# A change to a kernel

A Trainium2 kernel in raw Bass. Each change is traced through the code before it is run; then its result is given, and at the end why.

## The inputs

From the reference program:

~~~python
D_MODEL = 1024
BATCH = 1
SEQ = 2048
DEPTH = 1
CHUNK = 64
POOL_WIDTH = D_MODEL // 2
N_POOL_GROUPS = 4
POOL_GROUP = POOL_WIDTH // N_POOL_GROUPS
POOL_WINDOWS = (2, 4, 8, 16)
CONV_WIDTH = D_MODEL // 2
CONV_K = 3
N_BRANCHES = 2
N_EXPERTS = 64
TOP_K = 8
EXPERT_HIDDEN = 256
SHARED_HIDDEN = 256
ROUTED_SCALE = 2.5
ROW_BLOCK = 128
EPS = 1e-6
IN_COLS = POOL_WIDTH + 3 * CONV_WIDTH + N_BRANCHES * D_MODEL
kernel_name = "hybrid_pool_shortconv_moe_block"
_drawn_inputs = setup_inputs
def setup_inputs(seed: int = 0) -> dict:
    key = jax.random.key(seed)
    ks = jax.random.split(key, 24)
    f32 = jnp.float32
    nrm = lambda k, shape, fan_in: jax.random.normal(k, shape, f32) * (fan_in ** -0.5)
    d = D_MODEL
    return {
        "x": jax.random.normal(ks[0], (BATCH, SEQ, d), f32),
        "g_mix": 1.0 + 0.05 * jax.random.normal(ks[1], (d,), f32),
        "w_in": nrm(ks[2], (d, IN_COLS), d),
        "b_gate": 0.05 * jax.random.normal(ks[3], (N_BRANCHES * d,), f32),
        "w_pool_group": nrm(ks[4], (N_POOL_GROUPS, POOL_GROUP, POOL_GROUP), POOL_GROUP),
        "pool_scale": 1.0 + 0.1 * jax.random.normal(ks[5], (POOL_WIDTH,), f32),
        "w_pool_out": nrm(ks[6], (POOL_WIDTH, d), POOL_WIDTH),
        "conv_w": nrm(ks[7], (CONV_K, CONV_WIDTH), CONV_K),
        "w_conv_out": nrm(ks[8], (CONV_WIDTH, d), CONV_WIDTH),
        "w_o": nrm(ks[9], (d, d), d),
        "g_ffn": 1.0 + 0.05 * jax.random.normal(ks[10], (d,), f32),
        "w_router": nrm(ks[11], (d, N_EXPERTS), d),
        "router_bias": 0.01 * jax.random.normal(ks[12], (N_EXPERTS,), f32),
        "e_gate": nrm(ks[13], (N_EXPERTS, d, EXPERT_HIDDEN), d),
        "e_up": nrm(ks[14], (N_EXPERTS, d, EXPERT_HIDDEN), d),
        "e_down": nrm(ks[15], (N_EXPERTS, EXPERT_HIDDEN, d), EXPERT_HIDDEN),
        "s_gate": nrm(ks[16], (d, SHARED_HIDDEN), d),
        "s_up": nrm(ks[17], (d, SHARED_HIDDEN), d),
        "s_down": nrm(ks[18], (SHARED_HIDDEN, d), SHARED_HIDDEN),
        "g_final": 1.0 + 0.05 * jax.random.normal(ks[19], (d,), f32),
    }
def setup_inputs(seed=0):
    import zlib
    import numpy as np
    out = dict(_drawn_inputs(seed))
    spreads = {}
    factors = {}
    for name, (base, spread) in spreads.items():
        noise = np.random.default_rng([zlib.crc32(name.encode()), seed]).standard_normal(out[name].shape)
        drawn = base * np.exp(spread * noise) if base else spread * noise
        out[name] = __import__('jax').numpy.asarray(drawn.astype(out[name].dtype))
    for name, factor in factors.items():
        out[name] = (out[name] * factor).astype(out[name].dtype)
    return out
~~~

## The kernel

This version passes the check below. Parts that the changes do not touch are left out, as marked.

~~~python
# ... lines 1 to 4 stand in the diff
F32 = mybir.dt.float32
F32R = mybir.dt.float32r
BF16 = mybir.dt.bfloat16
I32 = mybir.dt.int32
U32 = mybir.dt.uint32
ALU = mybir.AluOpType
ACT = mybir.ActivationFunctionType
AX = mybir.AxisListType
P = 128
D = 1024
S = 2048
KD = D // P
T = 512
NCH = S // T
TT = T // P
NT = S // P
G = 4
# ... lines 22 to 24 left out
UNITS = 48
MERGE0, BACK0 = 4 * G, 4 * G + 3 * MT
NE = 64
TOPK = 8
H = 256
# ... lines 30 to 41 stand in the diff
    eng.wait_ge(sem, value)
def carry(eng, marks):
    eng.sem_inc(marks[eng.engine.name], 1)
def ds1(i):
    return bass.ds(i, 1)
# ... lines 47 to 50 left out
def build(nc, x, units, wgroup, pool_scale, conv_w, b_gate, g_mix, g_ffn, g_final, w_router,
# ... lines 52 to 75 stand in the diff
        ident = sb("eye", [P, P])
        tri = sb("triangle", [P, P])
        ones = sb("ones", [P, P])
# ... lines 79 to 88 left out
        wg = sb("wg", [P, G, P])
        wgh = sb("wgh", [P, G, P], F32R)
        wgl = sb("wgl", [P, G, P], F32R)
        raw = sb("raw", [P, 2, D])
# ... lines 93 to 106 left out
        h2 = sb("h2", [P, D])
        h2t = sb("h2t", [P, KD, P])
# ... lines 109 to 118 left out
        cv = sb("cv", [P, 2 + T])
# ... lines 120 to 125 left out
        biased = sb("biased", [P, NE])
        top = sb("top", [P, TOPK])
        idx = sb("idx", [P, TOPK], U32)
        idxf = sb("idxf", [P, TOPK])
        hot = sb("hot", [P, TOPK, NE])
        hotx = win[1][:, 0:TOPK * NE].rearrange("p (k e) -> p k e", k=TOPK)
# ... lines 132 to 158 stand in the diff
        ps_t8 = ps_t[:, :, :].rearrange("p b (k t) -> p (b k) t", t=P)
        ps_a = ctx.enter_context(nc.psum_tensor("ps_a", [P, 512], F32))
# ... lines 161 to 164 left out
        dram_set = sem("dram_set")
# ... lines 166 to 210 left out
        tab_a = sem("tab_a")
# ... lines 212 to 219 stand in the diff
            return bank.rearrange("p (k t) -> p k t", t=P)
# ... lines 221 to 228 left out
        def _(sp):
# ... lines 230 to 237 left out
            for i in range(2):
                sp.dma_start(x2[:, i:i + 1, :], x_chunks[0][:, i:i + 1, :]).then_inc(first_in[i], 16)
                if i == 0:
                    sp.dma_start(gmix[:, :], g_mix).then_inc(gmix_in, 16)
# ... lines 242 to 277 left out
        def _(pool):
# ... lines 279 to 306 left out
            nc.gpsimd.iota(blank[:, :, 0], pattern=[[1, P]], base=S, channel_multiplier=0)
            nc.gpsimd.memset(blank[:, :, 1], 0)
# ... lines 309 to 314 stand in the diff
            carry(pool, marks)
            pool.dma_start(acc[S:S + P, :], h2[:, :]).then_inc(dram_set, 16)
            pool.dma_start(lists[SHARED_LIST * ROWS:, :].rearrange("(p r) two -> p r two", p=P),
                           shared_list[:, :, :]).then_inc(dram_set, 16)
            at = 0
            while at < SHARED_LIST * ROWS:
                parts = min(P, (SHARED_LIST * ROWS - at) // P)
                rows = lists[at:at + parts * P, :].rearrange("(p r) two -> p r two", p=parts)
                last = at + parts * P == SHARED_LIST * ROWS
                pool.dma_start(rows, blank[0:parts, :, :]).then_inc(list_out if last else dram_set, 16)
# ... lines 325 to 330 stand in the diff
                    x_load(c * TT + (TT + 2 + i), i % 2)
            prep(0)
            pool.wait_ge(dram_set, SETS)
# ... lines 334 to 356 left out
            pool.wait_ge(list_out, 16 * TOPK * NT + 16)
# ... lines 358 to 363 stand in the diff
                nc.tensor.matmul(out_, sl, vh, start=first, stop=False)
                nc.tensor.matmul(out_, sh, vl, start=False, stop=False)
                return nc.tensor.matmul(out_, sh, vh, start=False, stop=last)
            def unit(u, k, out_):
                pe.wait_ge(unit_ready, u + 1)
                s = k % 2
                for kd in range(KD):
                    last = three(out_, uh[s][:, kd, :], ul[s][:, kd, :], hh[:, kd, :], hl[:, kd, :],
                                 kd == 0, kd == KD - 1)
                last.then_inc(unit_done, 1)
            def group(c, g):
                pe.wait_ge(pooled_split, c * G + g + 1)
                wait(pe, a_split, c * G + g)
# ... lines 377 to 380 left out
            def turn_x(n, s):
                pe.wait_ge(x_normed, n + 1)
                wait(pe, x_split, n)
# ... lines 384 to 523 left out
            pe.sem_inc(logits_done, 1)
            pe.sem_inc(ranked, 1)
            pe.wait_ge(ident_in_sb, 16)
            for i in range(TT):
                pe.wait_ge(x_normed, i + 1)
                wait(pe, x_split, i - 1)
# ... lines 530 to 532 left out
                last.then_inc(x_turned, 1)
# ... lines 534 to 542 left out
            pe.wait_ge(tab_a, 1)
            nc.tensor.matmul(banks[0][0:NE, 0:1], over[:, 0:NE], nblk[:, :], start=True, stop=True).then_inc(tab_b, 1)
            pe.wait_ge(tab_c, 1)
# ... lines 546 to 551 stand in the diff
                return nc.scalar.activation(dst, src, ACT.Copy, **kw)
            def split_hi(u, k):
# ... lines 554 to 556 left out
                wait(act, unit_done, u - 1)
                copy(uh[s][:, :, :].rearrange("p k n -> p (k n)"), raw[:, s, :]).then_inc(unit_hi, 1)
            def split_next(base, k):
                u = base + k + 2
                if not isinstance(u, int):
                    act.wait_ge(raw_in[k % 2], 8 * base + 16 * (k // 2 + 2))
# ... lines 563 to 567 left out
            def x_high(n, tok):
                act.wait_ge(x_turned, n + 1)
                copy(hh[:, :, tok], ps_t8[:, :, :]).then_inc(x_hi, 1)
            def y_square(i, added, col=YCOL):
                act.wait_ge(x2_added, added)
# ... lines 573 to 698 left out
        def _(dve):
# ... lines 700 to 964 left out
            V.tensor_copy(nblk_i[:, :], total[:, :])
            dve.drain()
# ... lines 967 to 973 stand in the diff
# ... lines 974 to 982 left out
            V.tensor_scalar(over[:, :], iota_j[:, :], bend[:, 0:1], None, ALU.is_ge).then_inc(tab_c, 1)
            dve.wait_ge(tab_d, 1)
            eid_ps, first_ps = banks[1][0:1, 0:NB], banks[2][0:1, 0:NB]
            V.tensor_copy(table[:, 0:NB], eid_ps)
            V.tensor_copy(eid_f[:, :], eid_ps)
# ... lines 988 to 1023 stand in the diff
        hid = sb("hid", [P, H])
# ... lines 1025 to 1045 stand in the diff
        xs_split = sem("xs_split")
# ... lines 1047 to 1053 left out
        y_ready = sem("y_ready")
        y_out = [sem(f"y_out{s}") for s in range(2)]
        acc_in = [sem(f"acc_in{s}") for s in range(2)]
        z_added = sem("z_added")
        z_mean = sem("z_mean")
        z_rstd = sem("z_rstd")
        z_normed = sem("z_normed")
# ... lines 1061 to 1084 stand in the diff
                    src = experts[e] if isinstance(e, int) else experts[ds1(e % (NE + 1))].rearrange(
# ... lines 1086 to 1156 stand in the diff
            n = pairs(pool)
# ... lines 1158 to 1170 stand in the diff
                pool.wait_ge(z_mean, t + 1)
                carry(pool, marks)
# ... lines 1173 to 1176 left out
                at = out_tiles[t] if isinstance(t, int) else out_tiles[ds1(t)].rearrange(
                    "a p d -> p (a d)")
                pool.dma_start(at, y[s][:, :]).then_inc(y_out[s], 16)
            with pool.Fori(0, SHARED_PAIRS) as m:
# ... lines 1181 to 1188 stand in the diff
            for t in (NT - 2, NT - 1):
                finish(t, t % 2)
            last = n + SHARED_PAIRS
# ... lines 1192 to 1198 stand in the diff
            def three(out_, sh, sl, vh, vl, first, last):
# ... lines 1200 to 1226 stand in the diff
                        last = three(ps_gu[s][:, :], xh[s][:, kd, :], xl[s][:, kd, :],
                                     ph_[:, b * 512:(b + 1) * 512], pl_[:, b * 512:(b + 1) * 512],
                                     kd == 0, kd == KD - 1)
# ... lines 1230 to 1245 stand in the diff
            def turn_hidden(j):
                pe.wait_ge(hid_ready, j + 1)
                wait(pe, hid_split, j)
                for kk in range(2):
                    last = nc.tensor.transpose(ps_h[:, kk, :], hid[:, kk * P:(kk + 1) * P], ident[:, :])
                last.then_inc(hid_turned, 1)
# ... lines 1252 to 1281 stand in the diff
            i = n + SHARED_PAIRS
            down(i * 2, 0, NE, NT - 2)
# ... lines 1284 to 1286 left out
        def _(act):
            def copy(dst, src, **kw):
                return nc.scalar.activation(dst, src, ACT.Copy, **kw)
            def pieces_hi(e, lo, hi, j):
                if lo < KP:
                    wait(act, gu_done, j)
                if hi > KP:
                    act.wait_ge(down_done, j + 1)
                for p in range(lo, hi):
                    act.wait_ge(piece_in[p], (e + 1) * 16)
                    at = (e % 2) * PIECES + p
                    dst = wh[:, at, :] if isinstance(at, int) else wh[:, ds1(at), :].rearrange(
                        "q a f -> q (a f)")
                    copy(dst, raw[:, p, :]).then_inc(piece_hi, 1)
# ... lines 1301 to 1307 stand in the diff
                nc.scalar.activation(sg[:, :], ps_gu[s][:, 0:H], ACT.Sigmoid).then_inc(gate_sig, 1)
            def hidden_high(j, s):
# ... lines 1310 to 1329 stand in the diff
                    j = i * 2 + d
# ... lines 1331 to 1345 stand in the diff
                                     accum_out=mean[:, s:s + 1]).then_inc(z_mean, 1)
            with act.Fori(0, SHARED_PAIRS) as m:
# ... lines 1348 to 1360 left out
        def _(dve):
            V = nc.vector
            def pieces_lo(e, lo, hi):
                for p in range(lo, hi):
                    dve.wait_ge(piece_hi, e * PIECES + (p + 1))
                    at = (e % 2) * PIECES + p
# ... lines 1367 to 1375 stand in the diff
                wait(dve, hid_turned, j)
                V.tensor_tensor(hid[:, :], ps_gu[s][:, 0:H], sg[:, :], ALU.mult)
# ... lines 1378 to 1380 left out
            def hidden_low(j, s):
# ... lines 1382 to 1395 stand in the diff
                for d in (1, 2):
                    j = i * 2 + d
# ... lines 1398 to 1413 stand in the diff
                                       in1=gfin[:, :], op0=ALU.mult, op1=ALU.mult
                                       ).then_inc(z_normed, 1)
            with dve.Fori(0, SHARED_PAIRS) as m:
                i = m + n
                for d in (1, 2):
                    s = d % 2
# ... lines 1420 to 1434 stand in the diff
    a = {k: np.asarray(v) for k, v in locals().items()}
    rows = lambda v: np.ascontiguousarray(np.broadcast_to(v.reshape(1, -1), (P, v.size)))
    slices = lambda w: w.reshape(-1, P, w.shape[1]).transpose(1, 0, 2)
# ... lines 1438 to 1441 left out
    units = []
# ... lines 1443 to 1447 left out
    wo = slices(a["w_o"])
    for h in range(2):
# ... lines 1450 to 1457 stand in the diff
    for e in range(NE):
        experts[e] = expert(a["e_gate"][e], a["e_up"][e], a["e_down"][e])
    t = np.arange(HALO)
    inv = np.stack([1.0 / np.minimum(t + 1, w) for w in WINDOWS]).astype(np.float32)
    iotas = np.zeros((3, P, NB), np.float32)
    iotas[0] = 1.0
# ... lines 1464 to 1493 left out
~~~

## The check

Each version is built for the chip and then run in the instruction-level simulator with its race detector on. The run must end, and the outputs must be finite and agree with the reference within bounds. A version can fail by a data race, a semaphore race, a deadlock, NaN or inf, wrong values, a read of memory that it has not written, or a refusal by the build. The simulator fills memory that was never written with NaN and refuses most reads of bytes that still belong to an earlier tile.

## Change 1, to the kernel above

~~~diff
--- before.py
+++ after.py
@@ -1,4 +1,5 @@
 from contextlib import ExitStack
+from typing import NamedTuple
 import numpy as np
 import concourse.bass as bass
 from concourse import mybir
@@ -30,12 +31,19 @@
 SCALE = 2.5
 EPS = 1e-6
 SHARED_BLOCKS = S // P
-NBMAX = S * TOPK // P + NE
-NB = NBMAX + SHARED_BLOCKS + 4
+NBMAX = S * TOPK // P + 2 * NE - 8
+NB = NBMAX + SHARED_BLOCKS + 8
+NBT = (NB + P - 1) // P
+Q = 4
+DQ = D // Q
 ROWS = S
 LISTS = NE + 2
 SHARED_LIST = NE + 1
 PIECES = 6
+class Slots(NamedTuple):
+    quarters: object
+    token: object
+    weight: object
 def wait(eng, sem, value):
     if isinstance(value, int) and value <= 0:
         return
@@ -52,24 +60,29 @@
           router_bias, experts, inv_count, ident, tri, iotas, out):
     acc = nc.dram_tensor("acc", [S + P, D], F32, kind="Internal").ap()
     h2_dram = nc.dram_tensor("h2_dram", [S + P, D], F32, kind="Internal").ap()
+    acc_odd = nc.dram_tensor("acc_odd", [S + P, D], F32, kind="Internal").ap()
     lists = nc.dram_tensor("lists", [LISTS * ROWS, 2], I32, kind="Internal").ap()
     with ExitStack() as ctx:
         def sem(name):
             return ctx.enter_context(nc.semaphore(name))
         marks = {n: sem(f"mark_{n}") for n in ("Pool", "PE", "DVE", "SP", "Activation")}
-        table = ctx.enter_context(nc.sbuf_tensor("table", [1, 3 * NB + 2], I32))
+        table = ctx.enter_context(nc.sbuf_tensor("table", [1, 2 * NB + 2], I32))
+        slots = Slots(ctx.enter_context(nc.sbuf_tensor("slot_quarters", [P, NB, Q], I32)),
+                      ctx.enter_context(nc.sbuf_tensor("slot_token", [P, NB], F32)),
+                      ctx.enter_context(nc.sbuf_tensor("slot_weight", [P, NB], F32)))
         expert_raw = ctx.enter_context(nc.sbuf_tensor("expert_raw", [P, PIECES, D], F32))
         piece_in = [sem(f"piece_in{p}") for p in range(PIECES)]
-        route(nc, sem, marks, table, expert_raw, piece_in, experts, acc, h2_dram, lists, x, units, wgroup, pool_scale, conv_w, b_gate,
-              g_mix, g_ffn, w_router, router_bias, inv_count, ident, tri, iotas)
-        mixture(nc, sem, marks, table, expert_raw, piece_in, acc, h2_dram, lists, experts, ident,
+        route(nc, sem, marks, table, slots, expert_raw, piece_in, experts, acc, acc_odd, h2_dram, lists, x, units,
+              wgroup, pool_scale, conv_w, b_gate, g_mix, g_ffn, w_router, router_bias, inv_count, ident, tri, iotas)
+        mixture(nc, sem, marks, table, slots, expert_raw, piece_in, (acc, acc_odd), h2_dram, experts, ident,
                 g_final, out)
-def route(nc, sem, marks, table, expert_raw, piece_in, experts, acc, h2_dram, lists, x, units, wgroup, pool_scale, conv_w, b_gate,
-          g_mix, g_ffn, w_router, router_bias, inv_count, ident_in, tri_in, iotas):
+def route(nc, sem, marks, table, slots, expert_raw, piece_in, experts, acc, acc_odd, h2_dram, lists, x, units,
+          wgroup, pool_scale, conv_w, b_gate, g_mix, g_ffn, w_router, router_bias, inv_count, ident_in, tri_in, iotas):
     x_tiles = x.rearrange("(n p) d -> n p d", p=P)
     acc_chunks = acc[0:S, :].rearrange("(c i p) d -> c p i d", p=P, i=TT)
     x_chunks = x.rearrange("(c i p) d -> c p i d", p=P, i=TT)
     h2_tiles = h2_dram.rearrange("(n p) d -> n p d", p=P)
+    list_blocks = lists.rearrange("(b p) two -> b (p two)", p=P)
     with ExitStack() as ctx:
         def sb(name, shape, dt=F32):
             return ctx.enter_context(nc.sbuf_tensor(name, shape, dt))
@@ -132,27 +145,32 @@
         mask = sb("mask", [P, NE])
         w8 = sb("w8", [P, TOPK])
         den = sb("den", [P, 1])
-        rank = sb("rank", [P, NE])
+        rank = biased[:, :]
         r8 = sb("r8", [P, TOPK])
         taken = sb("taken", [P, NE])
         total = sb("total", [NE, 1])
         tokid = sb("tokid", [P, NT], I32)
         pay = sb("pay", [P, TOPK, 2], I32)
         dest = sb("dest", [P, TOPK], I32)
-        tail_pay = sb("tail_pay", [P, TT, TOPK, 2], I32)
-        tail_dest = sb("tail_dest", [P, TT, TOPK], I32)
-        blank = sb("blank", [P, P, 2], I32)
-        shared_list = sb("shared_list", [P, S // P, 2], I32)
+        tail_pay = wg[:, 3, 0:2 * TT * TOPK].bitcast(I32).rearrange("p (i k two) -> p i k two", i=TT, two=2)
+        tail_dest = wg[:, 3, 2 * TT * TOPK:3 * TT * TOPK].bitcast(I32).rearrange("p (i k) -> p i k", i=TT)
+        blank = hot[:, 0:4, :].bitcast(I32).rearrange("p k (b two) -> p (k b) two", two=2)
+        shared_list = hot[:, 4, 0:2 * (S // P)].bitcast(I32).rearrange("p (b two) -> p b two", two=2)
         nblk_i = sb("nblk_i", [NE, 1], I32)
         nblk = sb("nblk", [NE, 1])
         bend = sb("bend", [NE, 1])
-        over = sb("over", [NE, NB])
-        eid_f = sb("eid_f", [1, NB])
-        bst_f = sb("bst_f", [1, NB])
-        row_f = sb("row_f", [1, NB])
-        first_f = sb("first_f", [1, NB])
+        over = h2t[0:NE, :, :].rearrange("e k t -> e (k t)")[:, 0:NB]
+        eid_f, bst_f = (raw[0:1, 1, NBT * P + k * NB:NBT * P + (k + 1) * NB] for k in range(2))
+        row_f = wg[0:1, :, :].rearrange("p g t -> p (g t)")[:, 0:NB]
+        first_f = cv[0:1, 0:NB]
         end_i = sb("end_i", [NE, 1], I32)
         odd = sb("odd", [NE, 1])
+        spread = h2t[:, KD - Q:KD, :]
+        row_i = sb("row_i", [P, NBT], I32)
+        block_list = raw[:, 0, 0:NBT * 2 * P].bitcast(I32).rearrange("p (t w) -> p t w", t=NBT)
+        block_tok = raw[:, 1, 0:NBT * P].rearrange("p (t w) -> p t w", t=NBT)
+        part_i = sb("part_i", [P, 1], I32)
+        quarter = sb("quarter", [P, 1])
         banks = [ctx.enter_context(nc.psum_tensor(f"bank{b}", [P, 512], F32)) for b in range(4)]
         ps_t = ctx.enter_context(nc.psum_tensor("ps_t", [P, 2, 512], F32))
         proj = [ps_t[:, 0, :], ps_t[:, 1, :]]
@@ -212,8 +230,16 @@
         tab_b = sem("tab_b")
         tab_c = sem("tab_c")
         tab_d = sem("tab_d")
+        rows_known = sem("rows_known")
+        rows_turned = sem("rows_turned")
+        rows_ready = sem("rows_ready")
+        block_in = [sem(f"block_in{t}") for t in range(NBT)]
+        tok_float = sem("tok_float")
+        tok_turned = sem("tok_turned")
+        tok_ready = sem("tok_ready")
+        tok_spread = sem("tok_spread")
         NCONST = 16 * 12
-        SETS = 16 * 10
+        SETS = 16 * (10 + S // P + 1)
         TAIL_HALVES = [(0, 0), (1, 0), (2, 0), (0, 1), (1, 1), (2, 1), (3, 0), (3, 1)]
         def first_turned(i, half):
             bank = (proj[half] if i % 2 == 0 else banks[half][:, :])
@@ -309,6 +335,7 @@
             nc.gpsimd.iota(shared_list[:, :, 0], pattern=[[1, S // P]], base=0,
                            channel_multiplier=S // P)
             nc.gpsimd.memset(shared_list[:, :, :].bitcast(F32)[:, :, 1], 1.0)
+            nc.gpsimd.iota(part_i[:, :], pattern=[[0, 1]], base=0, channel_multiplier=1)
             nc.gpsimd.iota(tokid[:, :], pattern=[[P, NT]], base=0, channel_multiplier=1
                            ).then_inc(rows_made, 1)
             pool.wait_ge(rows_made, 1)
@@ -325,6 +352,8 @@
                 at += parts * P
             x_norm(TT, TT)
             x_load(TT + 1, 1)
+            for i in range(0, S + P, P):
+                pool.dma_start(acc_odd[i:i + P, :], h2[:, :]).then_inc(dram_set, 16)
             def prep(c):
                 for i in range(TT):
                     x_norm(c * TT + (TT + 1 + i), i + 1)
@@ -358,6 +387,13 @@
             for s in range(2):
                 pool.wait_ge(x_in[s], 16 * (NCH * TT // 2 - 1))
             carry(pool, marks)
+            pool.wait_ge(rows_ready, 1)
+            carry(pool, marks)
+            for t in range(NBT):
+                w = min(P, NB - t * P)
+                nc.gpsimd.indirect_dma_start(
+                    block_list[0:w, t, :], None, list_blocks,
+                    bass.IndirectOffsetOnAxis(ap=row_i[0:w, t:t + 1], axis=0)).then_inc(block_in[t], 16)
         @block.tensor
         def _(pe):
             def three(out_, sh, sl, vh, vl, first, last):
@@ -546,6 +582,26 @@
             nc.tensor.matmul(banks[1][0:1, 0:NB], ones[0:NE, 0:1], over[:, :], start=True, stop=True)
             nc.tensor.matmul(banks[2][0:1, 0:NB], nblk[:, 0:1], over[:, :], start=True, stop=True
                              ).then_inc(tab_d, 1)
+            pe.wait_ge(rows_known, 1)
+            for t in range(NBT):
+                w = min(P, NB - t * P)
+                last = nc.tensor.matmul(banks[3][0:w, t:t + 1], row_f[0:1, t * P:t * P + w], ones[0:1, 0:1],
+                                        start=True, stop=True)
+            last.then_inc(rows_turned, 1)
+            pe.wait_ge(tok_float, 1)
+            for t in range(NBT):
+                w = min(P, NB - t * P)
+                pe.wait_ge(block_in[t], 16)
+                nc.tensor.transpose(proj[0][:, t * P:t * P + w], block_tok[0:w, t, :], ident[0:w, 0:w])
+                last = nc.tensor.transpose(proj[1][:, t * P:t * P + w],
+                                           block_list[0:w, t, :].bitcast(F32).rearrange(
+                                               "b (p two) -> b p two", two=2)[:, :, 1], ident[0:w, 0:w])
+            last.then_inc(tok_turned, 1)
+            pe.wait_ge(tok_ready, 1)
+            for g in range(Q):
+                last = nc.tensor.matmul(banks[g][:, 0:NB], spread[:, g, :], slots.token[:, :],
+                                        start=True, stop=True)
+            last.then_inc(tok_spread, 1)
         @block.scalar
         def _(act):
             def copy(dst, src, **kw):
@@ -967,7 +1023,7 @@
             V.tensor_scalar(nblk_i[:, :], nblk_i[:, :], 7, None, ALU.logical_shift_right)
             V.tensor_tensor(over[:, 0:NE], tri[0:NE, 0:NE], ident[0:NE, 0:NE], ALU.add)
             dve.drain()
-            V.tensor_scalar(nblk[:, :], nblk_i[:, :], 1, None, ALU.max).then_inc(tab_a, 1)
+            V.tensor_scalar(nblk[:, :], nblk_i[:, :], 2, None, ALU.max).then_inc(tab_a, 1)
             dve.wait_ge(tab_b, 1)
             V.tensor_copy(end_i[:, :], banks[0][0:NE, 0:1])
             dve.drain()
@@ -988,36 +1044,64 @@
             V.tensor_tensor(row_f[:, :], iota_j[0:1, :], first_ps, ALU.subtract)
             V.tensor_tensor(first_f[:, :], first_ps, iota_j[0:1, :], ALU.is_equal)
             V.tensor_scalar(over[0:1, :], eid_ps, NE - 0.5, None, ALU.is_lt)
-            V.tensor_copy(table[:, 3 * NB:3 * NB + 1], first_ps[:, NB - 1:NB])
+            V.tensor_copy(table[:, 2 * NB:2 * NB + 1], first_ps[:, NB - 1:NB])
             dve.drain()
             V.scalar_tensor_tensor(out=row_f[:, :], in0=eid_f[:, :], scalar=float(ROWS // P),
                                    in1=row_f[:, :], op0=ALU.mult, op1=ALU.add)
             V.tensor_scalar(eid_f[:, :], eid_f[:, :], 1.0, None, ALU.add)
-            V.tensor_tensor(first_f[:, :], first_f[:, :], over[0:1, :], ALU.mult)
-            V.tensor_scalar(table[:, 3 * NB + 1:3 * NB + 2], table[:, 3 * NB:3 * NB + 1], 1, None,
-                            ALU.logical_shift_right)
             V.tensor_scalar(bst_f[:, :], over[0:1, :], -float(ROWS // P), float(ROWS // P),
                             ALU.mult, ALU.add)
             dve.drain()
-            V.tensor_tensor(table[:, 2 * NB:3 * NB], first_f[:, :], eid_f[:, :], ALU.mult)
             V.tensor_tensor(row_f[:, :], row_f[:, :], bst_f[:, :], ALU.add)
             dve.drain()
-            V.tensor_scalar(table[:, NB:2 * NB], row_f[:, :], float(LISTS * ROWS // P - 1), None, ALU.min)
+            V.tensor_scalar(row_f[:, :], row_f[:, :], float(LISTS * ROWS // P - 1), None, ALU.min
+                            ).then_inc(rows_known, 1)
+            V.tensor_tensor(first_f[:, :], first_f[:, :], over[0:1, :], ALU.mult)
+            V.tensor_scalar(table[:, 2 * NB + 1:2 * NB + 2], table[:, 2 * NB:2 * NB + 1], 1, None,
+                            ALU.logical_shift_right)
             dve.drain()
-def mixture(nc, sem, marks, table, raw, piece_in, acc, h2_dram, lists, experts, ident_in, g_final, out):
-    acc_tiles = acc.rearrange("(n p) d -> n p d", p=P)
+            V.tensor_tensor(table[:, NB:2 * NB], first_f[:, :], eid_f[:, :], ALU.mult)
+            V.tensor_scalar(part_i[:, :], part_i[:, :], 5, None, ALU.logical_shift_right)
+            dve.drain()
+            V.tensor_copy(quarter[:, :], part_i[:, :])
+            for g in range(Q):
+                V.tensor_copy(spread[:, g, :].rearrange("p (q t) -> p q t", q=Q),
+                              ident[:, None, g * (P // Q):(g + 1) * (P // Q)].to_broadcast([P, Q, P // Q]))
+            dve.wait_ge(rows_turned, 1)
+            for t in range(NBT):
+                w = min(P, NB - t * P)
+                last = V.tensor_copy(row_i[0:w, t:t + 1], banks[3][0:w, t:t + 1])
+            last.then_inc(rows_ready, 1)
+            for t in range(NBT):
+                w = min(P, NB - t * P)
+                dve.wait_ge(block_in[t], 16)
+                last = V.tensor_copy(block_tok[0:w, t, :], block_list[0:w, t, :].rearrange(
+                    "b (p two) -> b p two", two=2)[:, :, 0])
+            last.then_inc(tok_float, 1)
+            dve.wait_ge(tok_turned, 1)
+            V.tensor_copy(slots.token[:, :], proj[0][:, 0:NB]).then_inc(tok_ready, 1)
+            V.tensor_copy(slots.weight[:, :], proj[1][:, 0:NB])
+            dve.wait_ge(tok_spread, 1)
+            for g in range(Q):
+                V.tensor_scalar(slots.quarters[:, :, g], banks[g][:, 0:NB], float(Q), quarter[:, 0:1],
+                                ALU.mult, ALU.add)
+            dve.drain()
+def mixture(nc, sem, marks, table, slots, raw, piece_in, accs, h2_dram, experts, ident_in, g_final, out):
+    acc_tiles = [a.rearrange("(n p) d -> n p d", p=P) for a in accs]
     out_tiles = out.rearrange("(n p) d -> n p d", p=P)
-    list_blocks = lists.rearrange("(b p) two -> b p two", p=P)
+    h2_quarters = h2_dram.rearrange("r (q d) -> (r q) d", q=Q)
     KP = KD // 2
+    PQ = P // Q
     with ExitStack() as ctx:
         def sb(name, shape, dt=F32):
             return ctx.enter_context(nc.sbuf_tensor(name, shape, dt))
         ident = sb("eye2", [P, P])
         wh = sb("expert_hi", [P, 2 * PIECES, D], F32R)
         wl = sb("expert_lo", [P, 2 * PIECES, D], F32R)
-        gidx = [sb(f"gidx{s}", [P, 2], I32) for s in range(2)]
-        sidx = [sb(f"sidx{s}", [P, 2], I32) for s in range(2)]
+        gidx = [sb(f"gidx{s}", [P, Q], I32) for s in range(2)]
+        sidx = [sb(f"sidx{s}", [P, 1], I32) for s in range(2)]
         xs = [sb(f"xs{s}", [P, D]) for s in range(2)]
+        xt = [sb(f"xt{s}", [P, D]) for s in range(2)]
         xh = [sb(f"xh{s}", [P, KD, P], F32R) for s in range(2)]
         xl = [sb(f"xl{s}", [P, KD, P], F32R) for s in range(2)]
         sg = sb("sg", [P, H])
@@ -1025,21 +1109,20 @@
         hth = [sb(f"hth{s}", [P, 2, P], F32R) for s in range(2)]
         htl = [sb(f"htl{s}", [P, 2, P], F32R) for s in range(2)]
         y = [sb(f"y{s}", [P, D]) for s in range(2)]
+        odd = [sb(f"odd{s}", [P, D]) for s in range(2)]
         gfin = sb("gfin", [P, D])
         junk = sb("junk2", [P, D], BF16)
         mean = sb("mean2", [P, 2])
         rstd = sb("rstd2", [P, 2])
         minus_half = sb("minus_half2", [P, 1])
-        ps_x = ctx.enter_context(nc.psum_tensor("ps_x", [P, KD, P], F32))
         ps_gu = [ctx.enter_context(nc.psum_tensor(f"ps_gu{s}", [P, 512], F32)) for s in range(2)]
         ps_h = ctx.enter_context(nc.psum_tensor("ps_h", [P, 2, P], F32))
-        ps_y = ctx.enter_context(nc.psum_tensor("ps_y", [P, D], F32))
+        ps_y = [ctx.enter_context(nc.psum_tensor(f"ps_y{s}", [P, D], F32)) for s in range(2)]
         ident_ready = sem("ident_ready")
         gfin_in = sem("gfin_in")
         piece_hi = sem("piece_hi")
         piece_ready = sem("piece_ready")
-        gidx_in = [sem(f"gidx_in{s}") for s in range(2)]
-        sidx_in = [sem(f"sidx_in{s}") for s in range(2)]
+        idx_ready = sem("idx_ready")
         xs_in = [sem(f"xs_in{s}") for s in range(2)]
         xs_turned = sem("xs_turned")
         xs_hi = sem("xs_hi")
@@ -1061,24 +1144,15 @@
         SHARED_PAIRS = SHARED_BLOCKS // 2 - 1
         block = ctx.enter_context(nc.Block())
         def pairs(eng):
-            return eng.value_load(table[0:1, 3 * NB + 1:3 * NB + 2], min_val=NE // 2,
+            return eng.value_load(table[0:1, 2 * NB + 1:2 * NB + 2], min_val=NE,
                                   max_val=NBMAX // 2)
         def expert_of(eng, j):
             at = slice(j, j + 1) if isinstance(j, int) else ds1(j)
             return eng.value_load(table[0:1, at], min_val=0, max_val=NE)
-        def to_split(eng, j):
-            at = bass.ds(j + 2 * NB, 1)
-            return eng.value_load(table[0:1, at], min_val=0, max_val=NE)
+        def opened(eng, j):
+            return eng.value_load(table[0:1, bass.ds(j + NB, 1)], min_val=0, max_val=NE)
         @block.sync
         def _(sp):
-            def list_rows(j):
-                at = slice(NB + j, NB + j + 1) if isinstance(j, int) else bass.ds(j + NB, 1)
-                row = sp.value_load(table[0:1, at], min_val=0, max_val=(LISTS * ROWS // P - 1))
-                return list_blocks[ds1(row)].rearrange("a p two -> p (a two)")
-            def gather_list(j, s):
-                sp.dma_start(gidx[s][:, :], list_rows(j)).then_inc(gidx_in[s], 16)
-            def scatter_list(j, s):
-                sp.dma_start(sidx[s][:, :], list_rows(j)).then_inc(sidx_in[s], 16)
             def load_expert(e):
                 for p in range(PIECES):
                     wait(sp, piece_ready, (e - 1) * PIECES + p + 1)
@@ -1086,71 +1160,50 @@
                         "a p f d -> p (a f) d")
                     sp.dma_start(raw[:, p, :], src[:, p, :]).then_inc(piece_in[p], 16)
             sp.dma_start(ident[:, :], ident_in).then_inc(ident_ready, 16)
-            for j in range(2):
-                gather_list(j, j)
-            for j in range(2):
-                sp.wait_ge(xs_in[j], 16)
-                gather_list(j + 2, j)
-            scatter_list(0, 0)
             load_expert(1)
             sp.dma_start(gfin[:, :], g_final).then_inc(gfin_in, 16)
-            sp.wait_ge(xs_in[0], 32)
-            gather_list(4, 0)
             load_expert(2)
             n = pairs(sp)
             with sp.Fori(0, n) as i:
                 for d in (1, 2):
-                    j = i * 2 + d
-                    s = d % 2
-                    if d == 1:
-                        sp.wait_ge(y_out[1], i * 16 + 16)
-                    else:
-                        sp.wait_ge(y_out[0], i * 16 + 32)
-                    scatter_list(j, s)
-                    sp.wait_ge(xs_in[s], i * 16 + (32 if d == 1 else 48))
-                    gather_list(j + 4, s)
-                    e = to_split(sp, j)
+                    e = opened(sp, i * 2 + d)
                     with sp.If(e > 0):
                         load_expert(e + 1)
-            sp.wait_ge(y_out[0], n * 16 + 16)
-            carry(sp, marks)
-            sp.wait_ge(y_out[1], n * 16 + 16)
-            carry(sp, marks)
-            sp.dma_start(y[0][:, :], acc_tiles[0]).then_inc(acc_in[0], 16)
+            for s in range(2):
+                sp.wait_ge(y_out[s], n * 16 + 16)
+                carry(sp, marks)
+            def load_tile(t, s):
+                at = [a[t] if isinstance(t, int) else a[ds1(t)].rearrange("a p d -> p (a d)")
+                      for a in acc_tiles]
+                sp.dma_start(y[s][:, :], at[0]).then_inc(acc_in[s], 16)
+                sp.dma_start(odd[s][:, :], at[1]).then_inc(acc_in[s], 16)
+            load_tile(0, 0)
             with sp.Fori(0, SHARED_PAIRS) as m:
-                i = m + n
                 for d in (1, 2):
                     s = d % 2
-                    sp.wait_ge(xs_in[s], i * 16 + (32 if d == 1 else 48))
-                    gather_list(i * 2 + (d + 4), s)
-                    sp.wait_ge(y_out[s], i * 16 + 16 * d)
-                    sp.dma_start(y[s][:, :], acc_tiles[ds1(m * 2 + d)].rearrange("a p d -> p (a d)")
-                                 ).then_inc(acc_in[s], 16)
+                    sp.wait_ge(y_out[s], (m + n) * 16 + 16 * d)
+                    load_tile(m * 2 + d, s)
             sp.wait_ge(y_out[1], (n + SHARED_PAIRS) * 16 + 16)
-            sp.dma_start(y[1][:, :], acc_tiles[NT - 1]).then_inc(acc_in[1], 16)
+            load_tile(NT - 1, 1)
             for p in range(PIECES):
                 sp.wait_ge(piece_in[p], 16 * (NE + 2))
-            for s in range(2):
-                sp.wait_ge(sidx_in[s], n * 16 + 16 * (1 - s))
-                carry(sp, marks)
-                sp.wait_ge(gidx_in[s], (n + SHARED_PAIRS) * 16 + (48 if s == 0 else 32))
-                carry(sp, marks)
         @block.gpsimd
         def _(pool):
             def gather(s):
-                nc.gpsimd.indirect_dma_start(
-                    xs[s][:, :], None, h2_dram,
-                    bass.IndirectOffsetOnAxis(ap=gidx[s][:, 0:1], axis=0)).then_inc(xs_in[s], 16)
+                for g in range(Q):
+                    nc.gpsimd.indirect_dma_start(
+                        xs[s][:, g * DQ:(g + 1) * DQ], None, h2_quarters,
+                        bass.IndirectOffsetOnAxis(ap=gidx[s][:, g:g + 1], axis=0)).then_inc(xs_in[s], 16)
             def scatter(s):
                 nc.gpsimd.indirect_dma_start(
-                    acc, bass.IndirectOffsetOnAxis(ap=sidx[s][:, 0:1], axis=0), y[s][:, :], None,
+                    accs[s], bass.IndirectOffsetOnAxis(ap=sidx[s][:, 0:1], axis=0), y[s][:, :], None,
                     compute_op=ALU.add).then_inc(y_out[s], 16)
             nc.gpsimd.memset(minus_half[:, :], -0.5)
-            for j in range(4):
+            for j in range(5):
                 if j == 2:
                     for s in range(2):
                         pool.dma_start(y[s][:, 0:P], h2_dram[S:S + P, 0:P]).then_inc(y_out[s], 16)
-                pool.wait_ge(gidx_in[j % 2], 16 * (j // 2 + 1))
+                pool.wait_ge(idx_ready, j + 1)
                 if j >= 2:
                     pool.wait_ge(xs_turned, j - 1)
                 gather(j % 2)
@@ -1158,13 +1211,12 @@
             with pool.Fori(0, n) as i:
                 for d in (1, 2):
                     s = d % 2
-                    pool.wait_ge(gidx_in[1 - s], i * 16 + 48)
-                    pool.wait_ge(xs_turned, i * 2 + (d + 2))
+                    pool.wait_ge(idx_ready, i * 2 + (d + 5))
+                    pool.wait_ge(xs_turned, i * 2 + (d + 4))
                     carry(pool, marks)
                     gather(1 - s)
-                    pool.wait_ge(y_ready, i * 2 + (d + 1))
-                    pool.wait_ge(sidx_in[1 - s], i * 16 + 16)
-                    pool.wait_ge(y_out[s], i * 16 + 16 * d)
+                    pool.wait_ge(y_ready, i * 2 + (d + 2))
+                    pool.wait_ge(y_out[1 - s], i * 16 + 16)
                     carry(pool, marks)
                     scatter(1 - s)
             def finish(t, s):
@@ -1181,8 +1233,8 @@
                 i = m + n
                 for d in (1, 2):
                     s = d % 2
-                    pool.wait_ge(gidx_in[1 - s], i * 16 + 48)
-                    pool.wait_ge(xs_turned, i * 2 + (d + 2))
+                    pool.wait_ge(idx_ready, i * 2 + (d + 5))
+                    pool.wait_ge(xs_turned, i * 2 + (d + 4))
                     carry(pool, marks)
                     gather(1 - s)
                     finish(m * 2 + (d - 1), 1 - s)
@@ -1192,7 +1244,7 @@
             for s in range(2):
                 pool.wait_ge(y_out[s], n * 16 + 16 * (1 + NT // 2))
                 carry(pool, marks)
-                pool.wait_ge(xs_in[s], last * 16 + 32)
+                pool.wait_ge(xs_in[s], last * 64 + (192 if s == 0 else 128))
                 carry(pool, marks)
         @block.tensor
         def _(pe):
@@ -1200,27 +1252,19 @@
                 nc.tensor.matmul(out_, sl, vh, start=first, stop=False)
                 nc.tensor.matmul(out_, sh, vl, start=False, stop=False)
                 return nc.tensor.matmul(out_, sh, vh, start=False, stop=last)
-            def turn(j, s, filled):
-                pe.wait_ge(xs_in[s], filled)
-                wait(pe, xs_split, j)
-                for kd in range(KD):
-                    last = nc.tensor.transpose(ps_x[:, kd, :], xs[s][:, kd * P:(kd + 1) * P],
-                                               ident[:, :])
-                last.then_inc(xs_turned, 1)
             def piece(slot, p):
                 if isinstance(slot, int):
                     return wh[:, slot * PIECES + p, :], wl[:, slot * PIECES + p, :]
                 return tuple(w[:, ds1(slot * PIECES + p), :].rearrange("q a f -> q (a f)")
                              for w in (wh, wl))
-            def gate_up(j, s, e, by_piece=False):
+            def gate_up(j, s, e):
                 pe.wait_ge(xs_split, j + 1)
                 wait(pe, hid_ready, j - 1)
-                if not by_piece:
-                    pe.wait_ge(piece_ready, e * PIECES + KP)
                 slot = e % 2
                 for p in range(KP):
-                    if by_piece:
-                        pe.wait_ge(piece_ready, e * PIECES + p + 1)
+                    if p in (0, KP - 1) or isinstance(j, int) and j == 0:
+                        ready = p + 1 if isinstance(j, int) and j == 0 or p else KP - 1
+                        pe.wait_ge(piece_ready, e * PIECES + ready)
                     ph_, pl_ = piece(slot, p)
                     for b in range(2):
                         kd = 2 * p + b
@@ -1230,16 +1274,17 @@
                 last.then_inc(gu_done, 1)
             def down(j, s, e, shared=None):
                 pe.wait_ge(hid_split, j + 1)
-                if shared is not None:
+                if shared is None:
+                    pe.wait_ge(y_ready, j + 1)
+                else:
+                    pe.wait_ge(y_ready, n * 2 + (1 + s))
                     pe.wait_ge(z_added, shared + 1)
-                if shared is None or not isinstance(shared, int):
-                    pe.wait_ge(y_ready, (j if shared is None else n * 2) + 1)
                 pe.wait_ge(piece_ready, e * PIECES + PIECES)
                 slot = e % 2
                 for kk in range(2):
                     ph_, pl_ = piece(slot, KP + kk)
                     for b in range(2):
-                        last = three(ps_y[:, b * 512:(b + 1) * 512], hth[s][:, kk, :],
+                        last = three(ps_y[s][:, b * 512:(b + 1) * 512], hth[s][:, kk, :],
                                      htl[s][:, kk, :], ph_[:, b * 512:(b + 1) * 512],
                                      pl_[:, b * 512:(b + 1) * 512], kk == 0, kk == 1)
                 last.then_inc(down_done, 1)
@@ -1252,30 +1297,23 @@
             pe.wait_ge(ident_ready, 16)
             pe.sem_inc(down_done, 1)
             n = pairs(pe)
-            turn(0, 0, 16)
-            turn(1, 1, 16)
-            gate_up(0, 0, 0, True)
-            turn(2, 0, 32)
+            gate_up(0, 0, 0)
             turn_hidden(0)
             gate_up(1, 1, expert_of(pe, 1))
             with pe.Fori(0, n) as i:
                 e0, e2 = expert_of(pe, i * 2), expert_of(pe, i * 2 + 2)
-                turn(i * 2 + 3, 1, i * 16 + 32)
                 down(i * 2, 0, e0)
                 turn_hidden(i * 2 + 1)
                 gate_up(i * 2 + 2, 0, e2)
                 e1, e3 = expert_of(pe, i * 2 + 1), expert_of(pe, i * 2 + 3)
-                turn(i * 2 + 4, 0, i * 16 + 48)
                 down(i * 2 + 1, 1, e1)
                 turn_hidden(i * 2 + 2)
                 gate_up(i * 2 + 3, 1, e3)
             with pe.Fori(0, SHARED_PAIRS) as m:
                 i = m + n
-                turn(i * 2 + 3, 1, i * 16 + 32)
                 down(i * 2, 0, NE, m * 2)
                 turn_hidden(i * 2 + 1)
                 gate_up(i * 2 + 2, 0, NE)
-                turn(i * 2 + 4, 0, i * 16 + 48)
                 down(i * 2 + 1, 1, NE, m * 2 + 1)
                 turn_hidden(i * 2 + 2)
                 gate_up(i * 2 + 3, 1, NE)
@@ -1301,7 +1339,7 @@
             def x_high(j, s):
                 act.wait_ge(xs_turned, j + 1)
                 wait(act, gu_done, j - 1)
-                copy(xh[s][:, :, :], ps_x[:, :, :]).then_inc(xs_hi, 1)
+                copy(xh[s][:, :, :].rearrange("p k t -> p (k t)"), xt[s][:, :]).then_inc(xs_hi, 1)
             def gate_sigmoid(j, s):
                 act.wait_ge(gu_done, j + 1)
                 wait(act, hid_ready, j)
@@ -1310,20 +1348,19 @@
                 act.wait_ge(hid_turned, j + 1)
                 act.wait_ge(down_done, j)
                 copy(hth[s][:, :, :], ps_h[:, :, :]).then_inc(hid_hi, 1)
-            def output(j, s, listed, added):
+            def output(j, s, added):
                 act.wait_ge(down_done, j + 2)
-                act.wait_ge(sidx_in[s], listed)
                 act.wait_ge(y_out[s], added)
-                copy(y[s][:, :], ps_y[:, :], scale=sidx[s][:, :].bitcast(F32)[:, 1:2]
-                     ).then_inc(y_ready, 1)
-            act.sem_inc(y_ready, 1)
+                copy(sidx[s][:, :], slots.token[:, ds1(j)])
+                copy(y[s][:, :], ps_y[s][:, :], scale=slots.weight[:, ds1(j)]).then_inc(y_ready, 1)
+            act.sem_inc(y_ready, 2)
             pieces_hi(0, 0, PIECES, 0)
             x_high(0, 0)
             x_high(1, 1)
             gate_sigmoid(0, 0)
             x_high(2, 0)
-            pieces_hi(1, 0, PIECES, 0)
             hidden_high(0, 0)
+            pieces_hi(1, 0, 3, 0)
             n = pairs(act)
             with act.Fori(0, n) as i:
                 for d in (1, 2):
@@ -1331,15 +1368,18 @@
                     s = d % 2
                     gate_sigmoid(j, s)
                     x_high(j + 2, s)
-                    e = to_split(act, j)
+                    before = opened(act, j - 1)
+                    with act.If(before > 0):
+                        pieces_hi(before, 3, KP, j)
+                    hidden_high(j, s)
+                    output(j - 1, 1 - s, i * 16 + 16)
+                    with act.If(before > 0):
+                        pieces_hi(before, KP, PIECES, j - 1)
+                    e = opened(act, j)
                     with act.If(e > 0):
-                        pieces_hi(e, 0, KP, j)
-                    output(j - 1, 1 - s, i * 16 + 16, i * 16 + 16)
-                    hidden_high(j, s)
-                    with act.If(e > 0):
-                        pieces_hi(e, KP, PIECES, j)
+                        pieces_hi(e, 0, 3, j)
             def square(t, s):
-                act.wait_ge(z_added, t + 2)
+                act.wait_ge(z_added, t + 3)
                 carry(act, marks)
                 act.drain()
                 nc.scalar.activation(junk[:, :], y[s][:, :], ACT.Square, scale=float(D) ** -0.5,
@@ -1367,9 +1407,18 @@
                     h_, l_ = (w[:, at, :] if isinstance(at, int) else w[:, ds1(at), :].rearrange(
                         "q a f -> q (a f)") for w in (wh, wl))
                     V.tensor_tensor(l_, raw[:, p, :], h_, ALU.subtract).then_inc(piece_ready, 1)
+            def x_turn(j, s, filled):
+                dve.wait_ge(xs_in[s], filled)
+                V.transpose(xt[s][:, :].rearrange("p (k g t) -> p g k t", k=KD, g=Q),
+                            xs[s][:, :].rearrange("p (g k t) -> p g k t", g=Q, k=KD)).then_inc(xs_turned, 1)
+            def x_index(j, s):
+                at = slots.quarters[:, j, :] if isinstance(j, int) else slots.quarters[
+                    :, ds1(j), :].rearrange("p a q -> p (a q)")
+                V.tensor_copy(gidx[s][:, :], at).then_inc(idx_ready, 1)
             def x_low(j, s):
                 dve.wait_ge(xs_hi, j + 1)
-                V.tensor_tensor(xl[s][:, :, :], ps_x[:, :, :], xh[s][:, :, :], ALU.subtract
+                V.tensor_tensor(xl[s][:, :, :].rearrange("p k t -> p (k t)"), xt[s][:, :],
+                                xh[s][:, :, :].rearrange("p k t -> p (k t)"), ALU.subtract
                                 ).then_inc(xs_split, 1)
             def hidden(j, s):
                 dve.wait_ge(gate_sig, j + 1)
@@ -1382,14 +1431,24 @@
                 dve.wait_ge(hid_hi, j + 1)
                 V.tensor_tensor(htl[s][:, :, :], ps_h[:, :, :], hth[s][:, :, :], ALU.subtract
                                 ).then_inc(hid_split, 1)
-            dve.sem_inc(z_added, 1)
+            dve.sem_inc(z_added, 2)
+            x_index(0, 0)
+            x_index(1, 1)
             pieces_lo(0, 0, PIECES)
+            x_turn(0, 0, 64)
+            x_index(2, 0)
             x_low(0, 0)
+            x_turn(1, 1, 64)
+            x_index(3, 1)
             x_low(1, 1)
+            x_turn(2, 0, 128)
+            x_index(4, 0)
             hidden(0, 0)
             x_low(2, 0)
-            pieces_lo(1, 0, PIECES)
             hidden_low(0, 0)
+            x_turn(3, 1, 128)
+            x_index(5, 1)
+            pieces_lo(1, 0, 3)
             dve.wait_ge(gfin_in, 16)
             n = pairs(dve)
             with dve.Fori(0, n) as i:
@@ -1398,16 +1457,23 @@
                     s = d % 2
                     hidden(j, s)
                     x_low(j + 2, s)
-                    e = to_split(dve, j)
+                    before = opened(dve, j - 1)
+                    with dve.If(before > 0):
+                        pieces_lo(before, 3, KP)
+                    hidden_low(j, s)
+                    x_turn(j + 3, 1 - s, i * 64 + (192 if d == 1 else 192))
+                    x_index(j + 5, 1 - s)
+                    with dve.If(before > 0):
+                        pieces_lo(before, KP, PIECES)
+                    e = opened(dve, j)
                     with dve.If(e > 0):
-                        pieces_lo(e, 0, KP)
-                    hidden_low(j, s)
-                    with dve.If(e > 0):
-                        pieces_lo(e, KP, PIECES)
+                        pieces_lo(e, 0, 3)
             def add_tile(t, s, j, loaded):
                 dve.wait_ge(acc_in[s], loaded)
+                V.tensor_tensor(y[s][:, :], y[s][:, :], odd[s][:, :], ALU.add)
+                dve.drain()
                 dve.wait_ge(down_done, j + 2)
-                V.tensor_tensor(y[s][:, :], y[s][:, :], ps_y[:, :], ALU.add).then_inc(z_added, 1)
+                V.tensor_tensor(y[s][:, :], y[s][:, :], ps_y[s][:, :], ALU.add).then_inc(z_added, 1)
             def scale_tile(t, s):
                 dve.wait_ge(z_rstd, t + 1)
                 V.scalar_tensor_tensor(out=y[s][:, :], in0=y[s][:, :], scalar=rstd[:, s:s + 1],
@@ -1420,15 +1486,17 @@
                     t = m * 2 + (d - 1)
                     hidden(i * 2 + d, s)
                     x_low(i * 2 + (d + 2), s)
-                    add_tile(t, 1 - s, i * 2 + (d - 1), m * 16 + 16)
+                    add_tile(t, 1 - s, i * 2 + (d - 1), m * 32 + 32)
                     hidden_low(i * 2 + d, s)
+                    x_turn(i * 2 + (d + 3), 1 - s, i * 64 + 192)
+                    x_index(i * 2 + (d + 5), 1 - s)
                     scale_tile(t, 1 - s)
             j = (n + SHARED_PAIRS) * 2
             hidden(j + 1, 1)
-            add_tile(NT - 2, 0, j, 8 * NT)
+            add_tile(NT - 2, 0, j, 16 * NT)
             hidden_low(j + 1, 1)
             scale_tile(NT - 2, 0)
-            add_tile(NT - 1, 1, j + 1, 8 * NT)
+            add_tile(NT - 1, 1, j + 1, 16 * NT)
             scale_tile(NT - 1, 1)
 def lay_out(x, g_mix, w_in, b_gate, w_pool_group, pool_scale, w_pool_out, conv_w, w_conv_out, w_o,
             g_ffn, w_router, router_bias, e_gate, e_up, e_down, s_gate, s_up, s_down, g_final):
@@ -1450,8 +1518,10 @@
         for v in range(4):
             units.append(wo[:, 2 * v:2 * v + 2, h * 512:(h + 1) * 512])
     units = np.stack([u.reshape(P, D) for u in units])
+    def quarters(w):
+        return w.reshape(Q, KD, P // Q, w.shape[1]).transpose(0, 2, 1, 3).reshape(P, KD, w.shape[1])
     def expert(gate, up, down):
-        gu = np.concatenate([slices(gate), slices(up)], axis=2).reshape(P, KD // 2, D)
+        gu = np.concatenate([quarters(gate), quarters(up)], axis=2).reshape(P, KD // 2, D)
         return np.concatenate([gu, slices(down)], axis=1)
     experts = np.empty((NE + 1, P, PIECES, D), np.float32)
     experts[NE] = expert(a["s_gate"], a["s_up"], a["s_down"])
~~~

### Trace

1. Hunks in order.
- Constants: `NBMAX` = 128 + 128 - 8 = 248, `NB` = 272, `NBT` = 3, `Q` = 4, `DQ` = 256.
- `build`: adds `acc_odd` and `slots`; `table` becomes 2*272+2 columns.
- Route buffers: `rank`, `blank`, `shared_list`, `tail_*`, `over`, `eid_f`, `bst_f`, `row_f`, `first_f` become views of `biased`, `hot`, `wg`, `h2t`, `raw`, `cv`.
- Route semaphores: `rows_*`, `block_in`, `tok_*`; `SETS` becomes 432.
- Pool (route): `part_i`, 17 fills of `acc_odd`, three block gathers.
- PE (route): turns rows and lists, then spreads tokens through `banks[0..3]`.
- DVE (route): `nblk` minimum 2, new table columns, `spread`, `quarter`, `slots`.
- Mixture buffers: four-column `gidx`, `xt`, `odd`, two `ps_y`, one `idx_ready`.
- SP: list loads removed.
- Pool (mixture): quarter gathers, five gathers ahead, two accumulators.
- PE, ACT and DVE: the turn moves to DVE, pieces split 3/1/2, `y_ready` and `z_added` seeded with 2.
- Layout: expert rows permuted by `quarters`.

2. `SETS`. The list has 65*2048/128 = 1040 rows of 128. That gives eight full blank DMAs and a last one of 16 partitions, which goes to `list_out`. So `dram_set` gets 1 + 1 + 8 = 10 increments of 16. `range(0, S + P, P)` adds 17. 16*27 = 432 equals `SETS`. Closed.

3. View sizes. `over` needs 272 of 1024 columns, and `first_f` 272 of 514. `row_f` uses columns 0..271 of `wg`, which are groups 0..2, while the tail views use 96 columns of group 3. `block_list` uses 768 of 1024 columns. `block_tok` ends at 384, and the two row views run 384..928. All fit. Does DVE write `hot` before the blank DMAs have read it? The deciding DVE waits are in lines left out, so this stays open.

4. Route tail. PE writes `banks[3][0:w, t]`, DVE copies to `row_i` and raises `rows_ready`, and Pool waits on it before gathering. `block_in[t]` at 16 precedes each read by DVE and by PE. `tok_float` precedes the transposes, and `tok_ready` precedes the matmuls into banks 0..3. The earlier bank readings of this tail are on DVE ahead of `tok_ready`. A 272-column fp32 output is 1088 bytes, inside one bank. No fault found here.

5. Are the quarter gather and the turn consistent? `banks[g][p, slot]` = token[32g + p%32], and `quarters` is 4*token + p//32. So `xs[32q+t, 256g+32k+u]` = h2[token(32g+t), 256q+32k+u]. The Trainium skill's VectorE page says the DVE transpose works only in 32x32 blocks. The result is `xt[32q+u, 128k+32g+t]`, so partition 32q+u of slice k holds feature 256q+32k+u. `quarters(w)` orders weight rows the same way. Values agree.

6. Slots of `xt`. `x_turn(j + 3, 1 - s)` overwrites block j+1. Its readers are `x_high(j+1)`, seen through `xs_hi` by `x_low(j+1)`, and `x_low(j+1)` itself, covered by the `xs_hi` wait of `x_low(j+2)`: `x_high(j+2)` had waited for the turn of block j+2, which DVE issues after `x_low(j+1)`. Closed.

7. Outputs. `y_ready` starts at 2. Pool's wait for block 2i+d-1 is 2i+d+2, which is exactly that block's output. The scatter wait `y_out[1 - s] >= i * 16 + 16` counts the initial fill plus i scatters of that parity, so adds into one accumulator stay serial. Even and odd blocks use different tensors. Closed.

8. Gathers, prologue. `for j in range(5)` gathers blocks 0,1,2,3,4 into slots 0,1,0,1,0. Each gather is four DMAs of 16. At the end `xs_in[0]` = 192 and `xs_in[1]` = 128. DVE in its prologue turns blocks 0..3, so `xs_turned` = 4, and indexes blocks 0..5, so `idx_ready` = 6. At that point `gidx[1]` holds block 5 and `gidx[0]` holds block 4.

9. First trip on Pool, i=0, d=1, s=1. The next block is 5, whose slot is 1. The code waits `idx_ready` >= 6 and `xs_turned` >= 5, then runs `gather(1 - s)`, which is `gather(0)`. Is slot 0 intended to carry block 6? DVE's d=1 trip (j=1) runs `x_turn(4, 0, 192)`, making `xs_turned` 5. It then runs `x_index(6, 0)`, which writes `gidx[0]` and makes `idx_ready` 7. Pool's threshold of 6 was met by `x_index(5, 1)`, and its threshold of 5 was met by the turn that precedes `x_index(6, 0)`.

10. Therefore nothing orders Pool's read of `gidx[0]` with DVE's write of it in `x_index(6, 0)`. DVE has no wait between its `xs_turned` increment and that write. `carry(pool, marks)` only increments Pool's own mark. The write and the gather are released by the same event. Could `xs_in[0] >= 192` order them? No: 192 was reached by block 4's gather, and the extra gather raises it to 256. Could Pool learn of the write from an `idx_ready` that already stands at 7? The required value is 6. The `idx_ready` wait also comes first, and Pool reaches it after gathering block 4, before DVE's d=1 work, so it does not require the seventh increment.

11. Following on, i=0, d=2, s=0. Pool runs `gather(1)` only after `xs_turned >= 6`. The sixth turn is DVE's `x_turn(5, 1, 192)`, which waits for `xs_in[1] >= 192`. That semaphore is at 128 and only Pool's third `gather(1)` raises it. Pool waits for DVE and DVE waits for Pool. Even if the race went unnoticed, the run would stop here on every schedule.

12. Middle and last trips. The same offset of one block holds for every i: d=1 needs slot 1 and names slot 0. The closing counts `last * 64 + (192 if s == 0 else 128)` match five gathers ahead plus one per slot and trip, so they do not mend the order. No middle trip is reached.

13. Remaining places. `load_tile` raises `acc_in[s]` by 32, and the final wait 16*NT = 256 is eight loads of 32. `z_added` seeded with 2 matches `t + 3` in `square`. ACT and DVE take pieces in the same order: 0..2, then 3, then 4..5. PE waits for piece 3 only where `p` is `KP - 1`. These agree.

14. Ranking. The first trip of the pair loop meets the unordered pair on `gidx[0]`, DVE's `x_index(6, 0)` against Pool's indirect gather. It is unordered on every schedule and comes before the circular wait of the second half-trip. With the race detector on, a data race is the forecast. If the detector does not count the gather's read of its index, the run deadlocks instead.

Verdict before the run: it fails with a data race (chance of passing: 3 in 100).

### Result

The version failed with a data race.

~~~text
RaceCondition: Single-core race (core 0)
READ(gidx0) without proper synchronization with prior op WRITE(gidx0) which is DVE instruction #1062, but this READ is only synchronized with DVE instructions through #1061.
Prior Instruction I-7765 : DVE TensorCopy out=[dt.int32@gidx0_set:[[4, 128], [1, 4]]] in=[dt.int32@slot_quarters_set:R[DVE_tmp_7772][[1088, 128], [1, 4]]]  update:S[idx_ready]++1
Current Instruction I-6303 :  PL DMACopy out=[dt.float32@xs0_set:[[1024, 128], [1, 256]]] in=[dt.float32@h2_dram_set:[[256, 8704], [1, 256]], dt.int32@gidx0_set:[[4, 128], [1, 1]], R[Pool_last_index_6301]] queue=qPoolDynamic mode=Copy oob_is_err=True cce_op=AluOpType.bypass single_packet=False ant_dge_precooked=False  update:S[xs_in0]+=16
~~~

## Trying a fix

Steps 9 and 10 found this: the READ of `gidx0` is Pool's `gather(1 - s)`; WRITE #1062 is `x_index(6, 0)`, while `xs_turned` covers only #1061. Block `2i + d + 4` needs `gather(s)`, matching the existing waits and closing counts. The shared loop has the same slip.

~~~diff
--- before.py
+++ after.py
@@ -1215,5 +1215,5 @@
                     pool.wait_ge(xs_turned, i * 2 + (d + 4))
                     carry(pool, marks)
-                    gather(1 - s)
+                    gather(s)
                     pool.wait_ge(y_ready, i * 2 + (d + 2))
                     pool.wait_ge(y_out[1 - s], i * 16 + 16)
@@ -1237,5 +1237,5 @@
                     pool.wait_ge(xs_turned, i * 2 + (d + 4))
                     carry(pool, marks)
-                    gather(1 - s)
+                    gather(s)
                     finish(m * 2 + (d - 1), 1 - s)
             for t in (NT - 2, NT - 1):
~~~

Block 5 now enters slot 1 after `idx_ready` reaches 6, and DVE rewrites `gidx[1]` only after `xs_in[1]` reaches 192. Blocks 6 and later alternate likewise, so the circular wait also disappears. The totals remain `last * 64 + 192` and `last * 64 + 128`. The `xs_turned` wait is one turn stricter than `xs` reuse needs, but that turn's gather was issued one half-trip earlier. Later scatters and the final loop had not run, so a hidden fault remains possible. Chance of passing: 87 in 100.

The patched version passed the check.

The run confirms that the check accepts `gather(s)` in both loops; the shared-loop line was not tested alone, and the patched version was not run on a chip. The patch cures the fault: each gather takes its own block's indices. It gives up no part of the change, and keeps five gathers ahead. "that turn's gather was issued one half-trip earlier" is false for the first half-trip: block 4's gather stands in the prologue.

## Why change 1 failed

The rule, from the message: a read must be ordered after the prior write itself. From the code, an index slot may be rewritten only after the gather that reads it has completed, so gather, wait and index copy must name one block.

Before the change they did. Four prologue gathers made `gather(1 - s)` fetch block `2i + d + 3`, the wait on `gidx_in[1 - s]` counted that slot's own list load, and SP reloaded a slot only after its `xs_in` count. A fifth prologue gather moved the block on by one and flipped its slot.

A chip would be harmed too: by the code, the circular wait of the second half-trip holds on every schedule (not run).

The trace in hindsight. Steps 8 to 10 decided it: five gathers, then a loop that names slot 0 where block 5 needs slot 1.

Step 10 is false in one place: "before DVE's d=1 work". Only `x_turn(4, 0, 192)` and what follows it on DVE need block 4's gather; `hidden(1, 1)` and `x_low(3, 1)` do not, so nothing fixes that order. The finding does not need it.

Step 11's circular wait recounts correctly but was not reached. In the patched version the first half-trip's gather of block 5 brings `xs_in[1]` to 192. Step 12's closing counts hold unchanged there.

Step 3 left the reuse of `hot` open on left-out lines. The patched version keeps that reuse, so the checker accepts it; the chip question is not settled by that.

To carry over. When a change deepens a prefetch over two alternating slots, list block, slot and semaphore value for the prologue and first loop trip. Check that each gather names its block's slot, and that its wait counts the write of the very index that it reads.
